# A change to a kernel

A Trainium2 kernel in Tile for eight cores. Each change is traced through the code before it is run; then its result is given, and at the end why.

## The inputs

From the reference program:

~~~python
D_MODEL = 1024
BATCH = 1
SEQ = 512
DEPTH = 1
HEAD_DIM = 64
ATTN_WIDTH = D_MODEL // 2
N_ATTN_HEADS = ATTN_WIDTH // HEAD_DIM
N_KV_HEADS = 2
KV_WIDTH = N_KV_HEADS * HEAD_DIM
WINDOW = 128
BLOCK = 128
ROPE_THETA = 500000.0
ROTARY_DIM = HEAD_DIM // 4
POOL_WINDOWS = (2, 4, 8, 16)
N_POOL_GROUPS = len(POOL_WINDOWS)
POOL_WIDTH = D_MODEL // 2
POOL_GROUP_WIDTH = POOL_WIDTH // N_POOL_GROUPS
MIX_WIDTH = ATTN_WIDTH + POOL_WIDTH
IN_WIDTH = ATTN_WIDTH + 2 * KV_WIDTH + POOL_WIDTH
D_FF = 2816
EPS = 1e-6
kernel_name = 'hybrid_window_gqa_multiscale_pool_macaron'
_drawn_inputs = setup_float32
def setup_float32(seed: int = 0) -> dict:
    key = jax.random.key(0)
    ks = jax.random.split(key, 18)
    f32 = jnp.float32
    L = DEPTH
    def nrm(k, shape, scale):
        return jax.random.normal(k, shape, f32) * scale
    def gain(k, shape, s=0.05):
        return 1.0 + s * jax.random.normal(k, shape, f32)
    return {
        'x': nrm(ks[0], (BATCH, SEQ, D_MODEL), 1.0),
        'ffn1_norm': gain(ks[1], (L, D_MODEL)),
        'ffn1_w_gate': nrm(ks[2], (L, D_MODEL, D_FF), D_MODEL ** -0.5),
        'ffn1_w_up': nrm(ks[3], (L, D_MODEL, D_FF), D_MODEL ** -0.5),
        'ffn1_w_down': nrm(ks[4], (L, D_FF, D_MODEL), D_FF ** -0.5),
        'mix_norm': gain(ks[5], (L, D_MODEL)),
        'w_in': nrm(ks[6], (L, D_MODEL, IN_WIDTH), D_MODEL ** -0.5),
        'sink_logits': nrm(ks[7], (L, N_ATTN_HEADS), 0.5),
        'pool_w': nrm(ks[8], (L, N_POOL_GROUPS, POOL_GROUP_WIDTH, POOL_GROUP_WIDTH), POOL_GROUP_WIDTH ** -0.5),
        'pool_scale': gain(ks[9], (L, POOL_WIDTH), 0.1),
        'w_out': nrm(ks[10], (L, MIX_WIDTH, D_MODEL), MIX_WIDTH ** -0.5),
        'ffn2_norm': gain(ks[11], (L, D_MODEL)),
        'ffn2_w_gate': nrm(ks[12], (L, D_MODEL, D_FF), D_MODEL ** -0.5),
        'ffn2_w_up': nrm(ks[13], (L, D_MODEL, D_FF), D_MODEL ** -0.5),
        'ffn2_w_down': nrm(ks[14], (L, D_FF, D_MODEL), D_FF ** -0.5),
        'final_norm': gain(ks[15], (D_MODEL,)),
    }
def setup_float32(seed=0):
    import zlib
    import numpy as np
    out = dict(_drawn_inputs(seed))
    spreads = {}
    factors = {'sink_logits': 64.0, 'ffn2_norm': 3.277}
    for name, (base, spread) in spreads.items():
        noise = np.random.default_rng([zlib.crc32(name.encode()), seed]).standard_normal(out[name].shape)
        drawn = base * np.exp(spread * noise) if base else spread * noise
        out[name] = jnp.asarray(drawn.astype(out[name].dtype))
    for name, factor in factors.items():
        out[name] = (out[name] * factor).astype(out[name].dtype)
    return out
def setup_inputs():
    return {k: jnp.asarray(v).astype(jnp.bfloat16) for k, v in setup_float32(0).items()}
~~~

## The kernel

This version passes the check below. Lines that stand in the diff are not repeated here, as marked.

~~~python
import ml_dtypes
import numpy as np
import concourse.bass as bass
from concourse import mybir
BF = mybir.dt.bfloat16
F32 = mybir.dt.float32
ACT = mybir.ActivationFunctionType
ALU = mybir.AluOpType
AX = mybir.AxisListType
GROUPS = [list(range(8))]
S, D, FS, EPS = 512, 1024, 352, 1e-6
# ... lines 12 to 17 stand in the diff
    t = ("core_a", "core_b", "hbm")
    spec = {}
    for f in ("ffn1", "ffn2"):
        spec[f + "_w_gate"] = (None, None, t)
        spec[f + "_w_up"] = (None, None, t)
        spec[f + "_w_down"] = (None, t, None)
    return spec
def _tables():
    pos = np.arange(S, dtype=np.float64)
    inv = 500000.0 ** (-np.arange(0, 16, 2, dtype=np.float64) / 16)
    ang = pos[:, None] * inv[None, :]
    cos = np.ones((64, S))
    sin = np.zeros((64, S))
    for i in range(16):
        cos[i] = np.cos(ang[:, i % 8])
        sin[i] = np.sin(ang[:, i % 8])
    cos = np.concatenate([cos, cos], 0)
    sin = np.concatenate([sin, sin], 0)
    rope = np.stack([cos, sin, cos / 8, sin / 8], 1)
    rope = rope.reshape(128, 4, 8, 64).transpose(2, 0, 1, 3).astype(np.float32)
    perm = np.zeros((128, 128), np.float32)
    for b in (0, 64):
        for i in range(8):
# ... lines 41 to 47 stand in the diff
        ok = (np.abs(q[:, None] - k[None, :]) <= 128) & (k >= 0)[None, :] & (k < S)[None, :]
        mask[r] = np.where(ok, 0.0, -1e30)
        for gi, w in enumerate(WINS):
            h = w // 2
            for t in range(64):
                tg = r * 64 + t
                row = np.zeros(S)
                for lo, hi in ((tg - h, tg + h - 1), (tg - h + 1, tg + h)):
# ... lines 56 to 71 stand in the diff
        def T(shape, dt, name, tag=None):
            return sb.tile(shape, dt, name=name, tag=tag or name)
        def B(i, shape, name, dt=F32):
            return ps.tile(shape, dt, name=name, tag=f"b{i}")
        x_tok = T([128, 4, D], BF, "x_tok")
        ident = T([128, 128], BF, "ident")
        grow_a = T([8, 128], BF, "grow_a")
        grow_b = T([28, 128], BF, "grow_b")
        wg = {f: T([128, KT, FS], BF, f + "g", "wg") for f in ("ffn1",)}
        wu = {f: T([128, KT, FS], BF, f + "u", "wu") for f in ("ffn1",)}
        wd = {f: T([128, 3, D], BF, f + "d") for f in ("ffn1", "ffn2")}
        x_own = T([64, D], BF, "x_own")
        w_in = T([128, KT, 1280], BF, "w_in")
        w_out = T([128, KT, D], BF, "w_out")
# ... lines 86 to 92 stand in the diff
        ones = T([128, 128], BF, "ones")
        eps_t = T([128, 1], F32, "eps_t")
        halfI = T([128, 128], BF, "halfI")
        gf1 = T([128, KT], F32, "gf1")
        gfb = T([128, 28], F32, "gfb")
        wk = T([128, KT, 2, 2, 2, 64], BF, "wk")
# ... lines 99 to 112 stand in the diff
            if after is not None:
                tc.add_manual_dep(d.ins, after.ins.name, mybir.DependencyInfo(mybir.DependencyClass.Sync, mybir.DependencyReason.DATA), reason="keeps the DMA queues free for the exchange")
            return d
        def wview(n):
            return ins[n][0].rearrange("(k p) f -> p k f", p=128)
        def load_gu(f, k0, k1, after=None):
            load(wg[f][:, k0:k1], wview(f + "_w_gate")[:, k0:k1], after)
            load(wu[f][:, k0:k1], wview(f + "_w_up")[:, k0:k1], after)
        def load_d(f, after=None):
            d_v = ins[f + "_w_down"][0]
            load(wd[f][:, 0:2], d_v[0:256].rearrange("(k p) d -> p k d", p=128), after)
            load(wd[f][0:96, 2], d_v[256:352], after)
        def rstd(ps_ap, out_ap, tmp_ap):
            nc.scalar.activation(tmp_ap, ps_ap, ACT.Ln, bias=eps_t[0:ps_ap.shape[0]], scale=1.0 / D)
# ... lines 127 to 133 stand in the diff
            def exchange(dst, src, **kw):
                s = next(nsem)
                inc = cc.remote_dma_broadcast_einops(dst, src, remote_sem=s, **kw)
                cc.wait_inc(s, inc, acquire=[dst])
            def heat(bank, n, name):
                w = B(bank, [128, 512], name)
                for i in range(n):
                    mm(w[:], warm[:, 0:128], warm[:], True, True)
            nc.scalar.dma_start(out=ident[:], in_=eye_d[:, :])
            nc.scalar.dma_start(out=grow_a[:], in_=ins["ffn1_norm"][0].rearrange("(k p) -> k p", p=128))
            nc.scalar.preload_act_table_set("natural_log_exp_and_others")
            xv = ins["x"][0].rearrange("(t p) d -> p t d", p=128)
            load(x_tok[:, 0], xv[:, 0])
            load_gu("ffn1", 0, 2)
            for t in range(1, 4):
                load(x_tok[:, t], xv[:, t])
            for k in (2, 4, 6):
                load_gu("ffn1", k, k + 2)
            load(x_own[:], ins["x"][0, bass.ds(pid * 64, 64), :])
            for i, n in enumerate(("mix_norm", "ffn2_norm")):
                load(grow_b[8 * i:8 * i + 8], ins[n][0].rearrange("(k p) -> k p", p=128))
            load(grow_b[16:24], ins["final_norm"][:].rearrange("(k p) -> k p", p=128))
            load(grow_b[24:28], ins["pool_scale"][0].rearrange("(k p) -> k p", p=128))
            load(sink[:], ins["sink_logits"][:, :])
            load_d("ffn1")
            wi_v = wview("w_in")
            load(w_in[:, :, 512:768], wi_v[:, :, 512:768])
            load(mask1[:], mask_d[bass.ds(pid, 1)].rearrange("o p c -> p (o c)"))
            load(w_in[:, 0:4, 768:1280], wi_v[:, 0:4, 768:1280])
            load(w_in[:, 0:4, 0:512], wi_v[:, 0:4, 0:512])
            load(w_in[:, 4:8, 768:1280], wi_v[:, 4:8, 768:1280])
# ... lines 165 to 171 stand in the diff
            nc.vector.memset(eps_t[:], EPS)
            for t in (kT_all, V2):
# ... lines 174 to 188 stand in the diff
            rs = T([128, 4], F32, "rs")
            ga = [B(m, [128, S], f"ga{m}") for m in range(3)]
# ... lines 191 to 231 stand in the diff
            rlo = T([128, 4], F32, "rlo")
            nc.vector.tensor_copy(rhi[:], rs[:])
            nc.vector.tensor_sub(rlo[:], rs[:], rhi[:])
            dg = T([128, 2, 4, 128], BF, "dg")
            for t in range(4):
                nc.vector.tensor_scalar(dg[:, 0, t], ident[:], rs[:, t:t + 1], None, ALU.mult)
                nc.vector.tensor_scalar(dg[:, 1, t], ident[:], rlo[:, t:t + 1], None, ALU.mult)
            for k in (2, 3):
                for a, w, m in accs:
                    o, n = FT[m]
                    mm(a[0:n], w["ffn1"][:, k, o:o + n], xT[:, k])
            def finish(f, i, ks, rhs):
                a, w, m = accs[i]
                o, n = FT[m]
                for k in ks:
                    mm(a[0:n], w[f][:, k, o:o + n], rhs(k), stop=k == ks[-1])
            hT = T([128, 3, S], BF, "hT")
            def gate_act(m, rb):
                n = FT[m][1]
                gs = T([128, S], F32, f"gs{m}", "gs")
                nc.vector.tensor_mul(gs[0:n], ga[m][0:n], rb[0:n])
                sg = T([128, S], BF, f"sg{m}", f"sg{m}")
                nc.scalar.activation(sg[0:n], gs[0:n], ACT.Silu)
                return sg
            def gate_scale(m, sg, rb):
                n = FT[m][1]
                sr = T([128, S], F32, f"sr{m}", f"sr{m}")
                nc.vector.tensor_mul(sr[0:n], sg[0:n], rb[0:n])
                return sr
            def up_mul(m, sr):
                n = FT[m][1]
                nc.vector.tensor_mul(hT[0:n, m], ua[m][0:n], sr[0:n])
            xk = lambda k: xT[:, k]
            K1 = (4, 5, 6, 7)
            finish("ffn1", 0, K1, xk)
            rbp = B(6, [128, S], "rbp")
            for j in range(2):
                mm(rbp[:], ones[:], dg[:, j].rearrange("p t c -> p (t c)"), start=j == 0, stop=j == 1)
            rb1 = T([128, S], F32, "rb1")
            nc.scalar.copy(rb1[:], rbp[:])
            sg0 = gate_act(0, rb1[:])
            finish("ffn1", 1, K1, xk)
            sg1 = gate_act(1, rb1[:])
            sr0 = gate_scale(0, sg0, rb1[:])
            finish("ffn1", 2, K1, xk)
            sg2 = gate_act(2, rb1[:])
            sr1 = gate_scale(1, sg1, rb1[:])
            finish("ffn1", 3, K1, xk)
            up_mul(0, sr0)
            sr2 = gate_scale(2, sg2, rb1[:])
            xop = B(7, [128, KT, 64], "xop", BF)
            for k in range(KT):
                nc.tensor.transpose(xop[:, k], x_own[:, k * 128:(k + 1) * 128], ident[0:64, 0:64])
            xoT = T([128, KT, 64], BF, "xoT")
            nc.scalar.copy(xoT[:], xop[:])
            finish("ffn1", 4, K1, xk)
            up_mul(1, sr1)
            gpb = B(6, [128, 28], "gpb", BF)
            nc.tensor.transpose(gpb[:], grow_b[:], ident[0:28, 0:28])
            nc.vector.tensor_copy(gfb[:], gpb[:])
            skp = B(7, [128, 8], "skp")
            mm(skp[:], ones[0:1, :], sink[:], True, True)
            for j in range(4):
                nc.gpsimd.tensor_copy(mask[:, j, 0:320], mask1[:])
            nc.vector.tensor_copy(mask[0:64, :, 320], skp[0:64, 0:8:2])
            nc.vector.tensor_copy(mask[64:128, :, 320], skp[64:128, 1:8:2])
            wkv = w_in[:, :, 512:640].rearrange("p k (g h) -> p k g h", g=2)
            for e in range(2):
                for k0 in (0, 4):
                    nc.gpsimd.tensor_copy(wk[:, k0:k0 + 4, 0, :, e], wkv[:, k0:k0 + 4])
                nc.gpsimd.tensor_scalar(wk[:, :, 1, :, e, 0:8], wkv[:, :, :, 8:16], -1.0, None, ALU.mult)
                nc.gpsimd.tensor_copy(wk[:, :, 1, :, e, 8:16], wkv[:, :, :, 0:8])
            finish("ffn1", 5, K1, xk)
            up_mul(2, sr2)
            nc.scalar.preload_act_table_set("natural_log_exp_and_others")
            yb = (6, 7, 0, 1, 2, 3, 0, 1)
            ys = {}
            def down1(d, ms):
                if d not in ys:
                    ys[d] = B(yb[d], [128, S], f"y{d}")
                for m in ms:
                    n = FT[m][1]
                    mm(ys[d][:], wd["ffn1"][0:n, m, d * 128:(d + 1) * 128], hT[0:n, m], start=m == 0, stop=m == 2)
            gate = {}
            for c, (d0, nd) in enumerate(Y1C):
                src = T([128, 8, nd, 64], BF, f"y1s{c}")
                if c == 0:
                    down1(0, (0, 1))
                    down1(1, (0, 1))
                    down1(0, (2,))
                    down1(1, (2,))
                for d in range(d0, d0 + nd):
                    if d > 1:
                        down1(d, range(3))
                    yv = ys[d][:].rearrange("p (s t) -> p s t", s=8)
                    if d == 7:
                        nc.scalar.copy(src[:, 0:4, d - d0], yv[:, 0:4])
                        gate[c] = nc.vector.tensor_copy(src[:, 4:8, d - d0], yv[:, 4:8])
                    elif d % 2 == 0:
                        nc.scalar.copy(src[:, :, d - d0], yv)
                    else:
                        gate[c] = nc.vector.tensor_copy(src[:, :, d - d0], yv)
                exchange(y1_dst[c][:], src[:], rearrange="R p S a t -> S p R a t")
            load(w_out[:, 4:6], wview("w_out")[:, 4:6], gate[2])
            load(w_out[:, 6:8], wview("w_out")[:, 6:8], gate[2])
            op = [B(6, [128, 4, 64], "opA"), B(7, [128, 4, 64], "opB")]
            xg = T([128, KT, 64], BF, "xg")
            sq = T([128, KT, 64], BF, "sq")
            kp = B(4, [128, 4, 64], "kp")
            vp = B(5, [64, 128], "vp")
# ... lines 342 to 375 stand in the diff
            rb = rbc[:, 0:64]
            rc = rbc[0:64, 64:65]
            def bc(ap, n):
                return ap.unsqueeze(1).to_broadcast([128, n, 64])
            kt1 = T([128, 2, 64], F32, "kt1")
            kt2 = T([128, 2, 64], F32, "kt2")
            k_src = T([128, 2, 64], BF, "k_src")
            nc.vector.tensor_mul(kt1[:], kp[:, 0:2], bc(rope[:, 0], 2))
            nc.vector.tensor_mul(kt2[:], kp[:, 2:4], bc(rope[:, 1], 2))
            nc.vector.tensor_add(kt1[:], kt1[:], kt2[:])
            nc.vector.tensor_mul(k_src[:], kt1[:], bc(rb, 2))
            exchange(kT_all[:, 2:10], k_src[:], repeat="R p g t -> S p R g t")
            v_src = T([64, 2, 2, 64], BF, "v_src")
            nc.scalar.activation(v_src[:], vp[:].rearrange("p (g h) -> p g h", g=2).unsqueeze(2).to_broadcast([64, 2, 2, 64]), ACT.Copy, scale=rc)
# ... lines 390 to 414 stand in the diff
            for j in range(4):
# ... lines 416 to 434 stand in the diff
            pt = {}
# ... lines 436 to 449 stand in the diff
            ap = [None, None]
            def pv(j):
                g = j // 2
                if j % 2 == 0:
                    ap[g] = B((2, 4)[g], [128, 2, 128], f"ap{g}")
                for c in range(3):
                    n = 128 if c < 2 else 64
                    mm(ap[g][:, j % 2], V2f[0:n, bass.ds(pid + 2 * c, 1), g * 128:(g + 1) * 128].rearrange("p o f -> p (o f)"), PT[j][0:n, c], start=c == 0 and j % 2 == 0, stop=c == 2 and j % 2 == 1)
            def av(g):
                nc.vector.tensor_copy(aT[0:64, 2 * g:2 * g + 2], ap[g][0:64, :, 0:64])
                nc.scalar.copy(aT[64:128, 2 * g:2 * g + 2], ap[g][64:128, :, 64:128])
            def proj(k, ds):
# ... lines 462 to 495 stand in the diff
            def g2(d0, nd):
                return gfb[:, 8 + d0:8 + d0 + nd].unsqueeze(2).to_broadcast([128, nd, 64])
            nc.vector.tensor_mul(x2s[0][:], op[0][:, 0:2], g2(0, 2))
            exchange(x2_dst[0][:], x2s[0][:], repeat="R p a t -> S p R a t")
            proj(3, (4, 5, 6, 7))
            nc.vector.tensor_mul(x2s[1][:, 0:4], op[1][:], g2(4, 4))
            nc.scalar.activation(sq2[:, 4:8], op[1][:], ACT.Square)
            proj(3, (2, 3))
            gate["x2"] = nc.vector.tensor_mul(x2s[1][:, 4:6], op[0][:, 2:4], g2(2, 2))
            exchange(x2_dst[1][:], x2s[1][:], repeat="R p a t -> S p R a t")
            nc.scalar.activation(sq2[:, 0:4], op[0][:], ACT.Square)
            st2 = B(5, [128, 64], "st2")
            for i, k in enumerate((4, 5, 6, 7, 0, 1, 2, 3)):
                mm(st2[:], ones[:], sq2[:, k], start=i == 0, stop=i == 7)
            rb2 = T([128, 64], F32, "rb2")
            gate["rb2"] = rstd(st2[:], rb2[:], lbc[:, 0:64])
            nc.scalar.preload_act_table_set("silu_and_others")
            exchange(r2_dst[:], rb2[:], repeat="R p t -> S p R t")
            load_d("ffn2", gate["rb2"])
# ... lines 515 to 521 stand in the diff
                    mm(a[0:n], w["ffn2"][:, k, o:o + n], x2_dst[0][:, :, k], start=k == 0)
            xk2 = lambda k: x2_dst[1][:, :, X2C[1].index(k)]
            r2 = r2_dst[:].rearrange("p r t -> p (r t)")
            K2 = X2C[1]
            finish("ffn2", 0, K2, xk2)
            sg0 = gate_act(0, r2)
            finish("ffn2", 1, K2, xk2)
            sg1 = gate_act(1, r2)
            sr0 = gate_scale(0, sg0, r2)
            finish("ffn2", 2, K2, xk2)
            sg2 = gate_act(2, r2)
            sr1 = gate_scale(1, sg1, r2)
            finish("ffn2", 3, K2, xk2)
            up_mul(0, sr0)
            sr2 = gate_scale(2, sg2, r2)
            finish("ffn2", 4, K2, xk2)
            up_mul(1, sr1)
            finish("ffn2", 5, K2, xk2)
# ... lines 540 to 591 stand in the diff
                    down2(0, 0, (2,))
                    zevac(0, 0)
                    down2(0, 1, (2,))
                    zevac(0, 1)
                for e in range(2 if c == 0 else 0, 4):
# ... lines 597 to 606 stand in the diff
~~~

## The check

Each version is built for the chip and then run in the instruction-level simulator with its race detector on. The run must end, and the outputs must be finite and agree with the reference within bounds. A version can fail by a data race, a semaphore race, a deadlock, NaN or inf, wrong values, a read of memory that it has not written, or a refusal by the build. The simulator fills memory that was never written with NaN and refuses most reads of bytes that still belong to an earlier tile. Tile gives a tile its slot at its first write; tiles of one tag take their slots in the order in which the code first writes them, while other ready work may be reordered; a deadlock over slots is found when the kernel is built.

## Change 1, to the kernel above

~~~diff
--- before.py
+++ after.py
@@ -12,6 +12,7 @@
 KT = D // 128
 FT = [(0, 128), (128, 128), (256, 96)]
 Y1C = [(0, 4), (4, 2), (6, 2)]
+Y2C = [(0, 32), (32, 16), (48, 16)]
 X2C = [(0, 1), (4, 5, 6, 7, 2, 3)]
 WINS = (2, 4, 8, 16)
 def input_shard_spec():
@@ -41,7 +42,8 @@
             perm[b + i + 8, b + i] = -1.0
             perm[b + i, b + i + 8] = 1.0
     mask = np.zeros((8, 128, 320), np.float32)
-    band = np.zeros((8, 64, 3, 4, 64), np.float32)
+    band = np.zeros((8, 64, 4, 64), np.float32)
+    halo = np.zeros((8, 8, 2, 4, 64), np.float32)
     for r in range(8):
         q = r * 64 + np.arange(128) % 64
         k = (r - 2) * 64 + np.arange(320)
@@ -56,16 +58,17 @@
                     a, b = max(lo, 0), min(hi + 1, S)
                     row[a:b] += 0.5 / (b - a)
                 row[tg] -= 1.0
-                for j in range(3):
-                    s0 = (r - 1 + j) * 64
-                    if 0 <= s0 < S:
-                        band[r, :, j, gi, t] = row[s0:s0 + 64]
+                band[r, :, gi, t] = row[r * 64:r * 64 + 64]
+                if r > 0:
+                    halo[r, :, 0, gi, t] = row[r * 64 - 8:r * 64]
+                if r < 7:
+                    halo[r, :, 1, gi, t] = row[r * 64 + 64:r * 64 + 72]
     b16 = ml_dtypes.bfloat16
-    return rope, perm.astype(b16), mask.astype(b16), band.astype(b16), np.eye(128, dtype=np.float32).astype(b16)
+    return rope, perm.astype(b16), mask.astype(b16), band.astype(b16), halo.astype(b16), np.eye(128, dtype=np.float32).astype(b16)
 def kernel(tc, ins, outs):
     nc = tc.nc
     out = outs[0]
-    rope_d, perm_d, mask_d, band_d, eye_d = (nc.inline_tensor(a, name=n) for a, n in zip(_tables(), ("t_rope", "t_perm", "t_mask", "t_band", "t_eye")))
+    rope_d, perm_d, mask_d, band_d, halo_d, eye_d = (nc.inline_tensor(a, name=n) for a, n in zip(_tables(), ("t_rope", "t_perm", "t_mask", "t_band", "t_halo", "t_eye")))
     pid = nc.partition_id()
     ET = mybir.EngineType
     with tc.sbuf_pool(name="sb", bufs=1) as sb, tc.psum_pool(name="ps", bufs=1) as ps:
@@ -86,7 +89,8 @@
         rope = T([128, 4, 64], F32, "rope")
         mask1 = T([128, 320], BF, "mask1")
         mask = T([128, 4, 321], BF, "mask")
-        band = T([64, 3, 4, 64], BF, "band")
+        band = T([64, 4, 64], BF, "band")
+        halo = T([8, 2, 4, 64], BF, "halo")
         perm = T([128, 128], BF, "perm")
         sink = T([1, 8], BF, "sink")
         pool_w = T([128, 4, 128], BF, "pool_w")
@@ -99,14 +103,15 @@
         kT_all = T([128, 12, 2, 64], BF, "kT_all")
         V2 = T([128, 12, 2, 2, 64], BF, "V2")
         V2f = V2[:].rearrange("p s g d h -> p s (g d h)")
-        pc_all = T([64, 10, 512], BF, "pc_all")
+        pc_lo = T([8, 9, 512], BF, "pc_lo")
+        pc_hi = T([8, 9, 512], BF, "pc_hi")
         qbd = T([128, 4, 128], BF, "qbd")
         y1_dst = [T([128, 8, n, 64], BF, f"y1d{c}") for c, (_, n) in enumerate(Y1C)]
         x2_dst = [T([128, 8, len(c), 64], BF, f"x2d{i}") for i, c in enumerate(X2C)]
         r2_dst = T([128, 8, 64], F32, "r2_dst")
-        y2_dst = [T([128, 8, 8, 32], BF, f"y2d{c}") for c in range(2)]
-        o_dst = [T([128, 8, 256], BF, f"o_dst{c}") for c in range(2)]
-        shared = [t[:] for t in (*y1_dst, *x2_dst, r2_dst, *y2_dst, kT_all, V2, pc_all, *o_dst)]
+        y2_dst = [T([128, 8, 8, n], BF, f"y2d{c}") for c, (_, n) in enumerate(Y2C)]
+        o_dst = [T([n, 8, D], BF, f"o_dst{c}") for c, (_, n) in enumerate(Y2C)]
+        shared = [t[:] for t in (*y1_dst, *x2_dst, r2_dst, *y2_dst, kT_all, V2, pc_lo, pc_hi, *o_dst)]
         warm = T([128, 512], BF, "warm")
         def load(dst, src, after=None):
             d = nc.sync.dma_start(out=dst, in_=src)
@@ -127,7 +132,7 @@
             return nc.scalar.activation(out_ap, tmp_ap, ACT.Exp, scale=-0.5)
         def mm(o, l, r, start=False, stop=False):
             return nc.tensor.matmul(o, lhsT=l, rhs=r, start=start, stop=stop)
-        with tc.collective(replica_groups=GROUPS, shared_outs=shared, sems=15) as cc, tc.manual_schedule(engines={ET.PE, ET.Activation, ET.DVE, ET.Pool, ET.SP}):
+        with tc.collective(replica_groups=GROUPS, shared_outs=shared, sems=18) as cc, tc.manual_schedule(engines={ET.PE, ET.Activation, ET.DVE, ET.Pool, ET.SP}):
             nsem = iter(cc.sems)
             def mo(o, l, r, start=False, stop=False):
                 return nc.tensor.matmul(o, lhsT=l, rhs=r, start=start, stop=stop, skip_group_check=True)
@@ -165,7 +170,8 @@
             load(w_in[:, 4:8, 0:512], wi_v[:, 4:8, 0:512])
             load(rope[:], rope_d[bass.ds(pid, 1)].rearrange("o p a t -> p (o a) t"))
             load(perm[:], perm_d[:, :])
-            load(band[:], band_d[bass.ds(pid, 1)].rearrange("o p a g t -> p (o a) g t"))
+            load(band[:], band_d[bass.ds(pid, 1)].rearrange("o p g t -> p (o g) t"))
+            load(halo[:], halo_d[bass.ds(pid, 1)].rearrange("o p a g t -> p (o a) g t"))
             load(pool_w[:], ins["pool_w"][0].rearrange("g c d -> c g d"))
             nc.vector.memset(warm[:], 0.0)
             nc.vector.memset(ones[:], 1.0)
@@ -174,15 +180,22 @@
                 nc.gpsimd.memset(t[:, 0:2], 0.0)
                 nc.gpsimd.memset(t[:, 10:12], 0.0)
             nc.gpsimd.memset(V2[64:128, 9:10], 0.0)
-            nc.gpsimd.memset(pc_all[:, 0:1], 0.0)
-            nc.gpsimd.memset(pc_all[:, 9:10], 0.0)
-            nc.gpsimd.memset(qbd[:], 0.0)
-            nc.gpsimd.memset(wk[:, :, 1], 0.0)
-            heat(7, 6, "heat0")
+            nc.gpsimd.memset(pc_lo[:, 0:1], 0.0)
+            nc.gpsimd.memset(pc_hi[:, 8:9], 0.0)
+            heat(7, 7, "heat0")
             gp = B(7, [128, 8], "gp", BF)
             nc.tensor.transpose(gp[:], grow_a[:], ident[0:8, 0:8])
             nc.vector.tensor_copy(gf1[:], gp[:])
+            for k in range(KT):
+                e = nc.vector if k < 2 else nc.gpsimd
+                for w in (wg, wu):
+                    e.tensor_scalar(w["ffn1"][:, k], w["ffn1"][:, k], gf1[:, k:k + 1], None, ALU.mult)
             nc.vector.tensor_scalar(halfI[:], ident[:], 0.5, None, ALU.mult)
+            nc.gpsimd.memset(qbd[:], 0.0)
+            nc.gpsimd.memset(wk[:, :, 1], 0.0)
+            P = [T([128, 384], BF, f"P{j}") for j in range(4)]
+            for j in range(4):
+                nc.gpsimd.memset(P[j][:, 320:384], 0.0)
             xT = T([128, KT, S], BF, "xT")
             ss = T([128, 4], F32, "ss")
             lt = T([128, 4], F32, "lt")
@@ -191,41 +204,28 @@
             ua = [B(3 + m, [128, S], f"ua{m}") for m in range(3)]
             accs = [(ga[m], wg, m) for m in range(3)] + [(ua[m], wu, m) for m in range(3)]
             xtp = {}
-            def square_act(t):
-                junk = T([128, D], BF, f"junk{t}", "junk")
-                nc.scalar.activation(junk[:], x_tok[:, t], ACT.Square, accum_out=ss[:, t:t + 1])
             def trans(t):
                 xtp[t] = B(6 + t % 2, [128, KT, 128], f"xtp{t}", BF)
                 for k in range(KT):
                     nc.tensor.transpose(xtp[t][:, k], x_tok[:, t, k * 128:(k + 1) * 128], ident[:])
-            def evac(t):
-                tk = slice(t * 128, t * 128 + 128)
-                nc.vector.tensor_mul(xT[:, 0:6, tk], xtp[t][:, 0:6], gf1[:, 0:6].unsqueeze(2).to_broadcast([128, 6, 128]))
-                for k in (6, 7):
-                    nc.scalar.activation(xT[:, k, tk], xtp[t][:, k], ACT.Copy, scale=gf1[:, k:k + 1])
+                nc.vector.tensor_copy(xT[:, :, t * 128:t * 128 + 128], xtp[t][:])
+                junk = T([128, D], BF, f"junk{t}", "junk")
+                nc.scalar.activation(junk[:], x_tok[:, t], ACT.Square, accum_out=ss[:, t:t + 1])
             def gu_tile(t):
                 tk = slice(t * 128, t * 128 + 128)
                 for k in range(2):
                     for a, w, m in accs:
                         o, n = FT[m]
                         mm(a[0:n, tk], w["ffn1"][:, k, o:o + n], xT[:, k, tk], start=t == 0 and k == 0)
-            square_act(0)
             trans(0)
-            evac(0)
+            heat(7, 1, "heat0b")
             trans(1)
-            square_act(1)
-            evac(1)
             gu_tile(0)
             trans(2)
-            evac(2)
             gu_tile(1)
             trans(3)
-            evac(3)
             gu_tile(2)
             gu_tile(3)
-            square_act(3)
-            junk = T([128, D], BF, "junkd", "dg")
-            nc.vector.scalar_tensor_tensor(junk[:], x_tok[:, 2], 1.0, x_tok[:, 2], ALU.mult, ALU.mult, accum_out=ss[:, 2:3])
             rstd(ss[:], rs[:], lt[:])
             nc.scalar.preload_act_table_set("silu_and_others")
             rhi = T([128, 4], BF, "rhi")
@@ -342,34 +342,44 @@
             stp = B(2, [128, 65], "stp")
             pp = B(3, [64, 512], "pp")
             qp = B(0, [128, 4, 64], "qp")
-            for c, (d0, nd) in enumerate(Y1C):
+            def h1_sum(c):
+                d0, nd = Y1C[c]
                 ds = slice(d0, d0 + nd)
                 a = op[d0 // 4][:, d0 % 4:d0 % 4 + nd]
-                heat(1, (0, 2, 4)[c], f"heat1{c}")
                 mo(a, ident[:], xoT[:, ds], start=d0 % 4 == 0)
                 for r in range(8):
                     mo(a, halfI[:], y1_dst[c][:, r], stop=r == 7)
                 nc.vector.tensor_mul(xg[:, ds], a, gfb[:, ds].unsqueeze(2).to_broadcast([128, nd, 64]))
                 nc.scalar.activation(sq[:, ds], a, ACT.Square)
-                ks = range(d0, d0 + nd)
-                for k in ks:
-                    f, l = k == 0, k == KT - 1
+            def k_mm(c):
+                for k in range(Y1C[c][0], sum(Y1C[c])):
                     for g in range(2):
                         for e in range(2):
-                            mm(kp[:, 2 * e + g], wk[:, k, e, g].rearrange("p a h -> p (a h)"), xg[:, k], start=f and g == 0 and e == 0, stop=l and g == 1 and e == 1)
-                for k in ks:
-                    l = k == KT - 1
+                            mm(kp[:, 2 * e + g], wk[:, k, e, g].rearrange("p a h -> p (a h)"), xg[:, k], start=k == 0 and g == 0 and e == 0, stop=k == KT - 1 and g == 1 and e == 1)
+            def st_mm(c):
+                for k in range(Y1C[c][0], sum(Y1C[c])):
                     if k == 0:
                         mm(stp[:], warm[:, 0:128], warm[:, 0:65], start=True)
                     mm(stp[0:64, 64:65], sq[:, k], ones[:, 0:1])
-                    mm(stp[:, 0:64], ones[:], sq[:, k], stop=l)
-                for k in ks:
-                    mm(vp[:], xg[:, k], w_in[:, k, 640:768], start=k == 0, stop=k == KT - 1)
+                    mm(stp[:, 0:64], ones[:], sq[:, k], stop=k == KT - 1)
+            def p_mm(ks):
                 for k in ks:
                     mm(pp[:], xg[:, k], w_in[:, k, 768:1280], start=k == 0, stop=k == KT - 1)
-                for k in ks:
-                    for j in range(4):
-                        mm(qp[:, j], w_in[:, k, j * 128:(j + 1) * 128], xg[:, k], start=k == 0 and j == 0, stop=k == KT - 1 and j == 3)
+            h1_sum(0)
+            h1_sum(1)
+            k_mm(0)
+            h1_sum(2)
+            st_mm(0)
+            k_mm(1)
+            st_mm(1)
+            k_mm(2)
+            st_mm(2)
+            for k in range(KT):
+                mm(vp[:], xg[:, k], w_in[:, k, 640:768], start=k == 0, stop=k == KT - 1)
+            for k in range(KT):
+                for j in range(4):
+                    mm(qp[:, j], w_in[:, k, j * 128:(j + 1) * 128], xg[:, k], start=k == 0 and j == 0, stop=k == KT - 1 and j == 3)
+            p_mm(range(5))
             rbc = T([128, 65], F32, "rbc")
             lbc = T([128, 65], F32, "lbc")
             rstd(stp[:], rbc[:], lbc[:])
@@ -390,25 +400,27 @@
             vf = v_src[:].rearrange("p g d h -> p (g d h)")
             exchange(V2f[0:64, 2:10], vf, repeat="R p f -> S p R f")
             exchange(V2f[64:128, 1:9], vf, repeat="R p f -> S p R f")
+            csr = T([128, 2, 64], F32, "csr")
+            nc.vector.tensor_mul(csr[:], rope[:, 2:4], bc(rb, 2))
+            qcs = T([128, 2, 4, 64], BF, "qcs")
+            for e in range(2):
+                nc.vector.tensor_mul(qcs[:, e], qp[:], bc(csr[:, e], 4))
+            qr = B(1, [128, 4, 64], "qr")
+            mm(qr[:], ident[:], qcs[:, 0], start=True)
+            mm(qr[:], perm[:], qcs[:, 1], stop=True)
+            nc.vector.tensor_copy(qbd[0:64, :, 0:64], qr[0:64])
+            nc.scalar.copy(qbd[64:128, :, 64:128], qr[64:128])
+            p_mm(range(5, 8))
             pc_src = T([64, 512], BF, "pc_src")
             gate["pc"] = nc.scalar.activation(pc_src[:], pp[:], ACT.Copy, scale=rc)
-            exchange(pc_all[:, 1:9], pc_src[:], repeat="R p f -> S p R f")
+            exchange(pc_hi[:, 0:8], pc_src[0:8], repeat="R p f -> S p R f")
+            exchange(pc_lo[:, 1:9], pc_src[56:64], repeat="R p f -> S p R f")
             for k in (0, 2):
                 load(w_out[:, k:k + 2], wview("w_out")[:, k:k + 2], gate["pc"])
             wg["ffn2"] = T([128, KT, FS], BF, "ffn2g", "wg")
             wu["ffn2"] = T([128, KT, FS], BF, "ffn2u", "wu")
             for k in (0, 4, 2, 6):
                 load_gu("ffn2", k, k + 2, gate["pc"])
-            qs = T([128, 4, 64], BF, "qs")
-            nc.vector.tensor_mul(qs[:], qp[:], bc(rb, 4))
-            qr = B(1, [128, 4, 64], "qr")
-            mm(qr[:], perm[:], qs[:], True, True)
-            qt1 = T([128, 4, 64], F32, "qt1")
-            qt2 = T([128, 4, 64], F32, "qt2")
-            nc.vector.tensor_mul(qt1[:], qs[:], bc(rope[:, 2], 4))
-            nc.vector.tensor_mul(qt2[:], qr[:], bc(rope[:, 3], 4))
-            nc.vector.tensor_add(qbd[0:64, :, 0:64], qt1[0:64], qt2[0:64])
-            nc.vector.tensor_add(qbd[64:128, :, 64:128], qt1[64:128], qt2[64:128])
             sp = [B(i, [128, 321], f"sp{j}") for j, i in enumerate((2, 4, 5, 0))]
             for j in range(4):
                 mm(sp[j][:], ident[:], mask[:, j], start=True)
@@ -416,19 +428,10 @@
                 mm(sp[j][:, 0:320].rearrange("p (a b) -> p a b", a=5), qbd[:, j], kT_all[:, bass.ds(pid, 5), j // 2], stop=True)
             nm = [T([128, 1], F32, f"nm{j}") for j in range(4)]
             dn = [T([128, 1], F32, f"dn{j}") for j in range(4)]
-            P = [T([128, 321], BF, f"P{j}") for j in range(4)]
             PT = [T([128, 3, 128], BF, f"PT{j}") for j in range(4)]
-            dps = B(3, [128, 4, 64], "dps")
-            for g in range(4):
-                for j in (1, 0, 2):
-                    if j == 1:
-                        l = pc_src[:, g * 128:(g + 1) * 128]
-                    else:
-                        l = pc_all[:, bass.ds(pid + j, 1), g * 128:(g + 1) * 128].rearrange("p o f -> p (o f)")
-                    mm(dps[:, g], l, band[:, j, g], start=g == 0 and j == 1, stop=g == 3 and j == 2)
             def smax(j):
                 nc.vector.tensor_reduce(nm[j][:], sp[j][:], axis=AX.X, op=ALU.max, negate=True)
-                nc.scalar.activation(P[j][:], sp[j][:], ACT.Exp, bias=nm[j][:], accum_out=dn[j][:])
+                nc.scalar.activation(P[j][:, 0:321], sp[j][:], ACT.Exp, bias=nm[j][:], accum_out=dn[j][:])
             def norm(j):
                 nc.vector.reciprocal(dn[j][:], dn[j][:])
                 nc.vector.tensor_scalar(P[j][:, 0:320], P[j][:, 0:320], dn[j][:], None, ALU.mult)
@@ -436,14 +439,11 @@
             def ptrans(j):
                 pt[j] = B((3, 1)[j % 2], [128, 3, 128], f"pt{j}", BF)
                 for c in range(3):
-                    n = 128 if c < 2 else 64
-                    nc.tensor.transpose(pt[j][0:n, c], P[j][:, c * 128:c * 128 + n], ident[:])
-                if j % 2:
-                    nc.scalar.copy(PT[j][:, 0:2], pt[j][:, 0:2])
-                    nc.scalar.copy(PT[j][0:64, 2], pt[j][0:64, 2])
+                    nc.tensor.transpose(pt[j][:, c], P[j][:, c * 128:c * 128 + 128], ident[:])
+                if j < 2:
+                    nc.vector.tensor_copy(PT[j][:], pt[j][:])
                 else:
-                    nc.vector.tensor_copy(PT[j][:, 0:2], pt[j][:, 0:2])
-                    nc.vector.tensor_copy(PT[j][0:64, 2], pt[j][0:64, 2])
+                    nc.scalar.copy(PT[j][:], pt[j][:])
             dT = T([128, 4, 64], BF, "dT")
             pT = T([128, 4, 64], BF, "pT")
             aT = T([128, 4, 64], BF, "aT")
@@ -462,34 +462,38 @@
                 r = pT[:, k - 4] if k >= 4 else aT[:, k]
                 for d in ds:
                     mo(op[d // 4][:, d % 4], w_out[:, k, d * 128:(d + 1) * 128], r, stop=k == 3)
-            smax(0)
-            smax(1)
+            for j in range(3):
+                smax(j)
             norm(0)
+            smax(3)
+            norm(1)
+            ptrans(0)
+            norm(2)
+            ptrans(1)
+            norm(3)
+            pv(0)
+            dps = B(0, [128, 4, 64], "dps")
+            for g in range(4):
+                gs_ = slice(g * 128, (g + 1) * 128)
+                mm(dps[:, g], pc_src[:, gs_], band[:, g], start=g == 0)
+                mm(dps[:, g], pc_lo[:, bass.ds(pid, 1), gs_].rearrange("p o f -> p (o f)"), halo[:, 0, g])
+                mm(dps[:, g], pc_hi[:, bass.ds(pid + 1, 1), gs_].rearrange("p o f -> p (o f)"), halo[:, 1, g], stop=g == 3)
             nc.scalar.copy(dT[:], dps[:])
-            yps = B(1, [128, 4, 64], "yps")
+            ptrans(2)
+            pv(1)
+            av(0)
+            yps = B(5, [128, 4, 64], "yps")
             for g in range(4):
                 mm(yps[:, g], pool_w[:, g], dT[:, g], start=g == 0, stop=g == 3)
-            ptrans(0)
-            smax(2)
-            norm(1)
             nc.vector.tensor_mul(pT[:], yps[:], gfb[:, 24:28].unsqueeze(2).to_broadcast([128, 4, 64]))
-            pv(0)
-            ptrans(1)
-            smax(3)
-            norm(2)
-            for k in (4, 5, 6, 7):
-                proj(k, range(8))
-            pv(1)
-            ptrans(2)
-            av(0)
-            norm(3)
-            pv(2)
             ptrans(3)
             proj(0, range(8))
+            pv(2)
             proj(1, range(8))
             pv(3)
             av(1)
-            proj(2, range(8))
+            for k in (4, 5, 6, 7, 2):
+                proj(k, range(8))
             proj(3, (0, 1))
             x2s = [T([128, len(c), 64], BF, f"x2s{i}") for i, c in enumerate(X2C)]
             sq2 = T([128, KT, 64], BF, "sq2")
@@ -515,7 +519,6 @@
             ga = [B(m, [128, S], f"ga2{m}") for m in range(3)]
             ua = [B(3 + m, [128, S], f"ua2{m}") for m in range(3)]
             accs = [(ga[m], wg, m) for m in range(3)] + [(ua[m], wu, m) for m in range(3)]
-            heat(0, 6, "heat2")
             for k in X2C[0]:
                 for a, w, m in accs:
                     o, n = FT[m]
@@ -540,52 +543,50 @@
             up_mul(2, sr2)
             nc.scalar.preload_act_table_set("natural_log_exp_and_others")
             hv = hT[:].rearrange("p m (s t) -> p m s t", s=8)
-            y2s = [T([128, 8, 8, 32], BF, f"y2s{c}", ("y1s0", "y2s1")[c]) for c in range(2)]
+            y2s = [T([128, 8, 8, n], BF, f"y2s{c}", "y1s0" if c == 0 else f"y2s{c}") for c, (_, n) in enumerate(Y2C)]
             yz = {}
             def down2(c, e, ms):
+                t0, nt = Y2C[c]
                 if (c, e) not in yz:
-                    yz[c, e] = B((0, 1, 2, 3, 4, 5, 0, 1)[4 * c + e], [128, 2, 256], f"z{c}{e}")
+                    yz[c, e] = B((4 * c + e) % 6, [128, 2, 8 * nt], f"z{c}{e}")
                 for m in ms:
                     n = FT[m][1]
                     for i in range(2):
                         d = 2 * e + i
-                        mm(yz[c, e][:, i], wd["ffn2"][0:n, m, d * 128:(d + 1) * 128], hv[0:n, m, :, 32 * c:32 * c + 32], start=m == 0 and i == 0, stop=m == 2 and i == 1)
+                        mm(yz[c, e][:, i], wd["ffn2"][0:n, m, d * 128:(d + 1) * 128], hv[0:n, m, :, t0:t0 + nt], start=m == 0 and i == 0, stop=m == 2 and i == 1)
             def zevac(c, e):
                 zv = yz[c, e][:].rearrange("p a (s t) -> p s a t", s=8)
                 o = y2s[c][:, :, 2 * e:2 * e + 2]
-                if e == 3:
-                    nc.scalar.copy(o[:, 0:4], zv[:, 0:4])
-                    nc.vector.tensor_copy(o[:, 4:8], zv[:, 4:8])
-                elif e % 2 == 0:
+                if e % 2 == 0:
                     nc.scalar.copy(o, zv)
                 else:
                     nc.vector.tensor_copy(o, zv)
-            def final(c, banks):
-                tk = slice(32 * c, 32 * c + 32)
-                h3g = T([128, KT, 32], BF, f"h3g{c}")
-                sq3 = T([128, KT, 32], BF, f"sq3{c}")
+            def final(c, b):
+                t0, nt = Y2C[c]
+                tk = slice(t0, t0 + nt)
+                h3g = T([128, KT, nt], BF, f"h3g{c}")
+                sq3 = T([128, KT, nt], BF, f"sq3{c}")
                 for h in range(2):
                     a = op[h][:, :, tk]
                     hs = slice(4 * h, 4 * h + 4)
                     for r in range(8):
                         mo(a, halfI[:], y2_dst[c][:, r, hs], stop=r == 7)
-                    nc.vector.tensor_mul(h3g[:, hs], a, gfb[:, 16 + 4 * h:20 + 4 * h].unsqueeze(2).to_broadcast([128, 4, 32]))
+                    nc.vector.tensor_mul(h3g[:, hs], a, gfb[:, 16 + 4 * h:20 + 4 * h].unsqueeze(2).to_broadcast([128, 4, nt]))
                     nc.scalar.activation(sq3[:, hs], a, ACT.Square)
-                st3 = B(banks[0], [128, 1], f"st3{c}")
-                for i in range(4):
-                    for k in range(KT):
-                        nc.tensor.matmul(st3[32 * i:32 * i + 32], lhsT=sq3[:, k], rhs=ones[:, 0:1], start=k == 0, stop=k == KT - 1, tile_position=(0, 32 * i))
-                rc3 = T([128, 1], F32, f"rc3{c}")
-                lc3 = T([128, 1], F32, f"lc3{c}")
+                st3 = B(b, [nt, 1], f"st3{c}")
+                for k in range(KT):
+                    mm(st3[:], sq3[:, k], ones[:, 0:1], start=k == 0, stop=k == KT - 1)
+                rc3 = T([nt, 1], F32, f"rc3{c}")
+                lc3 = T([nt, 1], F32, f"lc3{c}")
                 rstd(st3[:], rc3[:], lc3[:])
-                pf = B(banks[1], [128, 2, 128], f"pf{c}", BF)
+                pf = [B((b + 1 + h) % 6, [nt, 4, 128], f"pf{c}{h}", BF) for h in range(2)]
                 for k in range(KT):
-                    i = k // 2
-                    nc.tensor.transpose(pf[32 * i:32 * i + 32, k % 2], h3g[:, k], ident[:], tile_position=(0, 32 * i))
-                osr = T([128, 256], BF, f"osr{c}")
-                nc.vector.tensor_scalar(osr[:], pf[:].rearrange("p a b -> p (a b)"), rc3[:], None, ALU.mult)
+                    nc.tensor.transpose(pf[k // 4][:, k % 4], h3g[:, k], ident[:])
+                osr = T([nt, D], BF, f"osr{c}")
+                nc.vector.tensor_scalar(osr[:, 0:512], pf[0][:].rearrange("p a b -> p (a b)"), rc3[:], None, ALU.mult)
+                nc.scalar.activation(osr[:, 512:1024], pf[1][:].rearrange("p a b -> p (a b)"), ACT.Copy, scale=rc3[:])
                 exchange(o_dst[c][:], osr[:], repeat="R p f -> S p R f")
-            for c in range(2):
+            for c in range(len(Y2C)):
                 if c == 0:
                     down2(0, 0, (0, 1))
                     down2(0, 1, (0, 1))
@@ -597,10 +598,8 @@
                     down2(c, e, range(3))
                     zevac(c, e)
                 exchange(y2_dst[c][:], y2s[c][:], rearrange="R p S a t -> S p R a t")
-            final(0, (2, 3))
-            heat(0, 4, "heat3")
-            final(1, (4, 5))
-        for c in range(2):
-            ov = out[0].rearrange("(r c t) (i f) -> c i t r f", c=2, t=32, i=4)
-            for i in range(4):
-                (nc.sync if i % 2 else nc.scalar).dma_start(out=ov[c, i], in_=o_dst[c][32 * i:32 * i + 32])
+            final(0, 0)
+            final(1, 3)
+            final(2, 0)
+        for c, (t0, nt) in enumerate(Y2C):
+            nc.sync.dma_start(out=out[0].rearrange("(r t) d -> t r d", t=64)[t0:t0 + nt], in_=o_dst[c][:])
~~~

### Trace

1. The hunks, in diff order.
- `Y2C` splits the second down-projection's tokens 32/16/16.
- `band` shrinks to [64,4,64]. `halo` [8,2,4,64] is new, with a table and a load.
- `pc_all` becomes `pc_lo` and `pc_hi`, each [8,9,512].
- `y2_dst` and `o_dst` become three tiles each. `o_dst` is now [n,8,1024].
- `sems` goes from 15 to 18.
- The ffn1 norm gain moves from the `xT` evacuation into `wg`/`wu`. P is widened to 384 and its tail is zeroed early.
- `trans` takes over the evacuation and the square. `heat0b` is added in b7.
- The h1 loop splits into `h1_sum`, `k_mm`, `st_mm` and `p_mm`.
- Q rotation uses `csr`, `qcs` and two accumulating matmuls in b1.
- `dps` moves to b0 and `yps` to b5. The softmax order changes.
- `y2s`, `yz`, `final`, `osr` and the output DMA are reshaped.

2. Halo contents. Windows give h = 1, 2, 4, 8.
- The widest row spans tg-8 to tg+8. For t=0 the left end is r*64-8, which is `halo[r, 0, 0]`. For t=63 the right end is r*64+71, the last of `row[r * 64 + 64:r * 64 + 72]`.
- r=0 and r=7 leave their outer halves zero.
- `halo[r, :, 0, gi, t]` has 8 elements, as does the slice assigned to it.

3. Halo slots.
- `exchange(pc_lo[:, 1:9], pc_src[56:64])` puts source r in slot r+1. The read at `bass.ds(pid, 1)` gets source pid-1, and slot 0 for pid=0 comes from the memset.
- `pc_hi[:, 0:8]` puts source r in slot r, and `pid + 1` reads source pid+1. pid=7 reads slot 8, which `memset(pc_hi[:, 8:9], 0.0)` writes.
- Both operands of the K=8 matmuls start at partition 0. Every byte read is written.

4. Are there enough semaphores? The exchanges are y1 3, k 1, V 2, pc 2, x2 2, r2 1, y2 3 and o 3, which is 17 of 18. Before it was 14 of 15. The iterator does not run out.

5. Folding the gain.
- The loop scales k=0..7 of both weights once each: k<2 on DVE, the rest on GpSimd.
- `gf1` is a [P,1] float32 scalar in SBUF and nothing touches PSUM, so GpSimd may run it.
- The matmuls that read these columns come later in the text, and Tile tracks the write. The product x*g*w is kept, and `ss` was always taken from raw `x_tok`.

6. Front-end banks.
- b7 holds `heat0`, `gp`, `heat0b`, `xtp1`, `xtp3`. `gp` is read by the `gf1` copy, which comes before any DVE work that waits on PE's later transposes.
- b6 holds `xtp0`, then `xtp2`, and each is freed by its DVE copy. There is no cycle.

7. Q rotation. The old form was qs*cos/8 + (perm^T qs)*sin/8. The new form is ident@(q*cos/8*rb) + perm@(q*sin/8*rb).
- Are the sines equal at the paired rows? `sin[i]` uses `ang[:, i % 8]`, so rows i and i+8 match. Rows above 16 have sin 0. The permutation commutes with the scaling.
- `qr` in b1 has start on the first matmul and stop on the second, over the same 256 columns.

8. Attention order.
- b0 holds `qp`, `sp3`, `dps`. `sp3` is last read by `smax(3)`, before `dps`.
- b5 holds `vp`, `sp2`, `yps`, `st2`. b3 holds `pp`, `pt0`, `pt2`. b2 holds `stp`, `sp0`, `ap0`.
- PE runs ptrans 0, ptrans 1, pv 0, dps, ptrans 2, pv 1, yps. The ACT and DVE work it needs is earlier in their own orders.
- P columns 321..383 are zeroed and column 320 is written by Exp, so the full 128-wide third transpose reads written data. `pv` still takes only 64 rows of it.

9. Does SBUF still hold everything? The growth is not small, so it is summed.
- Each `o_dst` costs 8*1024*2 = 16384 bytes per partition, three make 49152, and the old two made 8192. That adds 40960.
- `pc_lo` plus `pc_hi` is 18432 against 10240, adding 8192. Three `osr` of 2048 against two of 512 add 5120. P adds 504.
- `qs`, `qt1` and `qt2` leave (2560), while `csr` and `qcs` bring 1536. `band` and `halo` cancel.
- The net is about +53750 bytes.
- The 8, 16 or 32 partitions of these tiles save nothing, since an allocation reserves its bytes on all 128 partitions.

10. The total for the new version, in bytes per partition.
- Weights and constants: x_tok 8192; ident, grow_a and grow_b 768; wg and wu 11264; wd 12288; x_own 2048; w_in 20480; w_out 16384; rope 1024; mask1 and mask about 3232; band, halo and perm 1792; pool_w 1024; ones and halfI 512; sink, eps_t, gf1 and gfb about 224; wk 8192. Sum about 87424.
- Shared and nearby: kT_all 3072; V2 6144; pc pair 18432; qbd 1024; y1_dst 8192; x2_dst 7168; r2_dst 2048; y2_dst 8192; o_dst 49152; warm 1024. Sum 104448, running total 191872.
- Front: P 3072; xT 8192; small statistics 160; junk 2048; dg 2048; hT 3072; gs 2048; sg 3072; sr 6144; rb1 2048; xoT 1024; y1s 8192; xg and sq 2048. Sum 43168, running total 235040.
- Rest: rbc and lbc about 576; K, V, csr, qcs and pc_src 4352; PT 3072; nm and dn 256; dT, pT and aT 1536; x2s, sq2 and rb2 2176; y2s1 and y2s2 4096; h3g and sq3 2048; osr 6144; small ones 200. Running total about 259500.

11. Test of that sum. Subtracting 53750 gives about 205750 for the passing version. The Trainium skill's SBUF page gives 224 KiB active and about 208 KiB usable, or 212992 bytes. The old sum fits with some 7 KB spare, which supports the count. The new one is about 46 KB over the usable space and 30 KB over even the 229376 physical bytes.

12. Can tags share it away? `T` uses `tag or name` in a `bufs=1` pool, so `o_dst0..2`, `pc_lo`, `pc_hi` and `osr0..2` each hold their own slot. Only `y2s0` reuses `y1s0`, `junk` reuses one slot, and `wg`/`wu` are shared; all are already counted once. Unseen lines could only add tiles.

13. The tail. `st3` is [nt,1]. `pf` tiles are in banks (b+1+h)%6: 1 and 2, then 4 and 5, then 1 and 2. The rows of `o_dst` match `(r t) d -> t r d`. This is consistent arithmetic.

14. Weighing. The dataflow, slots, banks and semaphores traced all close. The space total does not, and it is fixed on every schedule. The forecast is that the build will refuse the kernel for lack of SBUF, before any instruction is simulated. What remains in doubt is only whether the allocator could pack tiles of few partitions together.

Verdict before the run: the build refuses it (chance of passing: 8 in 100).

### Result

The version was refused by the build.

~~~text
ValueError: Not enough space for pool "sb" with 254.53125 kb per partition, max_allocated=0 in MemoryType.SB. There was 207.8740234375 kb per partition left
Pool allocated at kernel.py:82
~~~

## Trying a fix

Steps 9 to 11 found it: pool "sb" asks for 254.53125 kb, while 207.8740234375 kb was left, so 46.66 kb must go. Packing features over four partition groups in `o_dst` and `osr`, and both halos into one tile, supplies that without dropping the 32/16/16 split.

~~~diff
--- before.py
+++ after.py
@@ -44,5 +44,5 @@
     mask = np.zeros((8, 128, 320), np.float32)
     band = np.zeros((8, 64, 4, 64), np.float32)
-    halo = np.zeros((8, 8, 2, 4, 64), np.float32)
+    halo = np.zeros((8, 16, 4, 64), np.float32)
     for r in range(8):
         q = r * 64 + np.arange(128) % 64
@@ -61,7 +61,7 @@
                 band[r, :, gi, t] = row[r * 64:r * 64 + 64]
                 if r > 0:
-                    halo[r, :, 0, gi, t] = row[r * 64 - 8:r * 64]
+                    halo[r, 0:8, gi, t] = row[r * 64 - 8:r * 64]
                 if r < 7:
-                    halo[r, :, 1, gi, t] = row[r * 64 + 64:r * 64 + 72]
+                    halo[r, 8:16, gi, t] = row[r * 64 + 64:r * 64 + 72]
     b16 = ml_dtypes.bfloat16
     return rope, perm.astype(b16), mask.astype(b16), band.astype(b16), halo.astype(b16), np.eye(128, dtype=np.float32).astype(b16)
@@ -91,5 +91,5 @@
         mask = T([128, 4, 321], BF, "mask")
         band = T([64, 4, 64], BF, "band")
-        halo = T([8, 2, 4, 64], BF, "halo")
+        halo = T([16, 4, 64], BF, "halo")
         perm = T([128, 128], BF, "perm")
         sink = T([1, 8], BF, "sink")
@@ -104,6 +104,5 @@
         V2 = T([128, 12, 2, 2, 64], BF, "V2")
         V2f = V2[:].rearrange("p s g d h -> p s (g d h)")
-        pc_lo = T([8, 9, 512], BF, "pc_lo")
-        pc_hi = T([8, 9, 512], BF, "pc_hi")
+        pc_h = T([16, 10, 512], BF, "pc_h")
         qbd = T([128, 4, 128], BF, "qbd")
         y1_dst = [T([128, 8, n, 64], BF, f"y1d{c}") for c, (_, n) in enumerate(Y1C)]
@@ -111,6 +110,6 @@
         r2_dst = T([128, 8, 64], F32, "r2_dst")
         y2_dst = [T([128, 8, 8, n], BF, f"y2d{c}") for c, (_, n) in enumerate(Y2C)]
-        o_dst = [T([n, 8, D], BF, f"o_dst{c}") for c, (_, n) in enumerate(Y2C)]
-        shared = [t[:] for t in (*y1_dst, *x2_dst, r2_dst, *y2_dst, kT_all, V2, pc_lo, pc_hi, *o_dst)]
+        o_dst = [T([128, 8, 256], BF, f"o_dst{c}") for c in range(len(Y2C))]
+        shared = [t[:] for t in (*y1_dst, *x2_dst, r2_dst, *y2_dst, kT_all, V2, pc_h, *o_dst)]
         warm = T([128, 512], BF, "warm")
         def load(dst, src, after=None):
@@ -172,5 +171,5 @@
             load(perm[:], perm_d[:, :])
             load(band[:], band_d[bass.ds(pid, 1)].rearrange("o p g t -> p (o g) t"))
-            load(halo[:], halo_d[bass.ds(pid, 1)].rearrange("o p a g t -> p (o a) g t"))
+            load(halo[:], halo_d[bass.ds(pid, 1)].rearrange("o p g t -> p (o g) t"))
             load(pool_w[:], ins["pool_w"][0].rearrange("g c d -> c g d"))
             nc.vector.memset(warm[:], 0.0)
@@ -181,6 +180,6 @@
                 nc.gpsimd.memset(t[:, 10:12], 0.0)
             nc.gpsimd.memset(V2[64:128, 9:10], 0.0)
-            nc.gpsimd.memset(pc_lo[:, 0:1], 0.0)
-            nc.gpsimd.memset(pc_hi[:, 8:9], 0.0)
+            nc.gpsimd.memset(pc_h[:, 1:2], 0.0)
+            nc.gpsimd.memset(pc_h[:, 8:9], 0.0)
             heat(7, 7, "heat0")
             gp = B(7, [128, 8], "gp", BF)
@@ -414,6 +413,6 @@
             pc_src = T([64, 512], BF, "pc_src")
             gate["pc"] = nc.scalar.activation(pc_src[:], pp[:], ACT.Copy, scale=rc)
-            exchange(pc_hi[:, 0:8], pc_src[0:8], repeat="R p f -> S p R f")
-            exchange(pc_lo[:, 1:9], pc_src[56:64], repeat="R p f -> S p R f")
+            exchange(pc_h[8:16, 0:8], pc_src[0:8], repeat="R p f -> S p R f")
+            exchange(pc_h[0:8, 2:10], pc_src[56:64], repeat="R p f -> S p R f")
             for k in (0, 2):
                 load(w_out[:, k:k + 2], wview("w_out")[:, k:k + 2], gate["pc"])
@@ -477,6 +476,5 @@
                 gs_ = slice(g * 128, (g + 1) * 128)
                 mm(dps[:, g], pc_src[:, gs_], band[:, g], start=g == 0)
-                mm(dps[:, g], pc_lo[:, bass.ds(pid, 1), gs_].rearrange("p o f -> p (o f)"), halo[:, 0, g])
-                mm(dps[:, g], pc_hi[:, bass.ds(pid + 1, 1), gs_].rearrange("p o f -> p (o f)"), halo[:, 1, g], stop=g == 3)
+                mm(dps[:, g], pc_h[:, bass.ds(pid + 1, 1), gs_].rearrange("p o f -> p (o f)"), halo[:, g], stop=g == 3)
             nc.scalar.copy(dT[:], dps[:])
             ptrans(2)
@@ -565,6 +563,9 @@
                 t0, nt = Y2C[c]
                 tk = slice(t0, t0 + nt)
-                h3g = T([128, KT, nt], BF, f"h3g{c}")
-                sq3 = T([128, KT, nt], BF, f"sq3{c}")
+                h3g = T([128, KT, 32], BF, f"h3g{c}")
+                sq3 = T([128, KT, 32], BF, f"sq3{c}")
+                if nt < 32:
+                    nc.gpsimd.memset(h3g[:, :, nt:32], 0.0)
+                    nc.gpsimd.memset(sq3[:, :, nt:32], 0.0)
                 for h in range(2):
                     a = op[h][:, :, tk]
@@ -572,18 +573,19 @@
                     for r in range(8):
                         mo(a, halfI[:], y2_dst[c][:, r, hs], stop=r == 7)
-                    nc.vector.tensor_mul(h3g[:, hs], a, gfb[:, 16 + 4 * h:20 + 4 * h].unsqueeze(2).to_broadcast([128, 4, nt]))
-                    nc.scalar.activation(sq3[:, hs], a, ACT.Square)
-                st3 = B(b, [nt, 1], f"st3{c}")
+                    nc.vector.tensor_mul(h3g[:, hs, 0:nt], a, gfb[:, 16 + 4 * h:20 + 4 * h].unsqueeze(2).to_broadcast([128, 4, nt]))
+                    nc.scalar.activation(sq3[:, hs, 0:nt], a, ACT.Square)
+                st3 = B(b, [128, 1], f"st3{c}")
+                for i in range(4):
+                    for k in range(KT):
+                        nc.tensor.matmul(st3[32 * i:32 * i + 32], lhsT=sq3[:, k], rhs=ones[:, 0:1], start=k == 0, stop=k == KT - 1, tile_position=(0, 32 * i))
+                rc3 = T([128, 1], F32, f"rc3{c}")
+                lc3 = T([128, 1], F32, f"lc3{c}")
+                rstd(st3[:], rc3[:], lc3[:])
+                pf = B(b + 1, [128, 2, 128], f"pf{c}", BF)
                 for k in range(KT):
-                    mm(st3[:], sq3[:, k], ones[:, 0:1], start=k == 0, stop=k == KT - 1)
-                rc3 = T([nt, 1], F32, f"rc3{c}")
-                lc3 = T([nt, 1], F32, f"lc3{c}")
-                rstd(st3[:], rc3[:], lc3[:])
-                pf = [B((b + 1 + h) % 6, [nt, 4, 128], f"pf{c}{h}", BF) for h in range(2)]
-                for k in range(KT):
-                    nc.tensor.transpose(pf[k // 4][:, k % 4], h3g[:, k], ident[:])
-                osr = T([nt, D], BF, f"osr{c}")
-                nc.vector.tensor_scalar(osr[:, 0:512], pf[0][:].rearrange("p a b -> p (a b)"), rc3[:], None, ALU.mult)
-                nc.scalar.activation(osr[:, 512:1024], pf[1][:].rearrange("p a b -> p (a b)"), ACT.Copy, scale=rc3[:])
+                    i = k // 2
+                    nc.tensor.transpose(pf[32 * i:32 * i + 32, k % 2], h3g[:, k], ident[:], tile_position=(0, 32 * i))
+                osr = T([128, 256], BF, f"osr{c}")
+                nc.vector.tensor_scalar(osr[:], pf[:].rearrange("p a b -> p (a b)"), rc3[:], None, ALU.mult)
                 exchange(o_dst[c][:], osr[:], repeat="R p f -> S p R f")
             for c in range(len(Y2C)):
@@ -603,3 +605,5 @@
             final(2, 0)
         for c, (t0, nt) in enumerate(Y2C):
-            nc.sync.dma_start(out=out[0].rearrange("(r t) d -> t r d", t=64)[t0:t0 + nt], in_=o_dst[c][:])
+            ov = out[0].rearrange("(r t) (i f) -> i t r f", t=64, i=4)
+            for i in range(4):
+                (nc.sync if i % 2 else nc.scalar).dma_start(out=ov[i, t0:t0 + nt], in_=o_dst[c][32 * i:32 * i + nt])
~~~

The savings are 36864 bytes in `o_dst`, 4608 in `osr`, 8192 in the halo destinations and 512 in `halo`, less 1024 for padded `h3g` and `sq3`: 49152 bytes, or 48 kb. The pool falls to about 206.53 kb. The padding is zeroed before use. Risks are the 8-partition exchanges at partitions 8 and 56, memset slots that peers rewrite, as `V2` already has, and an unrelated fault that the build refusal hid. Chance of passing: 72 in 100.

The patched version passed the check.

The pass confirms that a pool about 48 kb smaller fits and that no further fault shows in the check; the patched version was not run on a chip. The patch cures the shortage. It gives up the output rows of 1024 features, the DVE and ACT split of the `osr` evacuation, and unpadded output exchanges for the 16-token chunks. The 32/16/16 split and the halos stay. By the count, the output repacking alone would fall short; no run tested it alone.

## Why change 1 failed

The rule is that a pool adds up `bufs` slots per tag, which is one here, each with the padded free bytes of its largest tile on all 128 partitions. The old `o_dst` pair used all 128 partitions and cost 8192 bytes, while the three new tiles cost 49152. With the other tiles the growth is 53696 bytes, from 206944 in the passing kernel to 260640, and the message leaves 212863. The Trainium skill's SBUF page agrees with the limit, with about 208 KiB usable.

On a chip. The build refuses this version, so no program exists and nothing reaches a chip.

The trace in hindsight. The forecast of a refusal was right. Steps 9 to 11 decided it, but two entries of step 10 are false. `X2C` is `[(0, 1), (4, 5, 6, 7, 2, 3)]`, two and six entries, so "x2_dst 7168" should be 8192, and "x2s, sq2 and rb2 2176" should be 2304. These 1152 bytes, with 192 for the six padded `rc3` and `lc3` tiles in place of "small ones 200", bring the total to the message's 260640 bytes. Step 9 is false in "P adds 504": a tile of 321 bfloat16 columns takes 672 bytes once padded to 32, so P adds 384. With the two extra `rc3` and `lc3` tiles the net growth is 53696 bytes, so the "205750" of step 11 should be 206944 and its spare room is 5919 bytes, not 7 KB.

Step 7 is false in "Rows above 16 have sin 0": `sin = np.concatenate([sin, sin], 0)` makes rows 64 to 79 nonzero as well, and `perm` covers them through `for b in (0, 64)`. It also writes "perm@(q*sin/8*rb)" for the new form, but `mm(qr[:], perm[:], qcs[:, 1], stop=True)` multiplies by the transpose of `perm`, as the old form did; `perm` is antisymmetric, so the untransposed product would have the opposite sign. Step 12 is false in "Only `y2s0` reuses `y1s0`, `junk` reuses one slot, and `wg`/`wu` are shared": all the `gs` tiles share tag `gs` too, and the `sg` and `sr` tiles of the second feed-forward reuse the slots of the first, though step 10 counted each of these slots once.

The refusal settles the doubt whether tiles of few partitions are packed together: they are not. The patched version then ran the front end, the Q rotation and the attention order that steps 5 to 8 trace, and passed. It replaces the halo slots of step 3 and the tail of step 13.

To carry over. When a change moves a tile's elements from partitions to the free axis, as [128, 8, 256] to [n, 8, 1024], multiply out the free bytes of every copy and add up the whole pool, since few partitions save no space.
